# A change to a kernel

A Trainium2 kernel in Tile. Each change is traced through the code before it is run; then its result is given, and at the end why.

## The inputs

From the reference program:

~~~python
D_MODEL = 1024
BATCH = 1
SEQ = 256
DEPTH = 1
HEAD_DIM = 64
SWA_Q_HEADS = 8
SWA_KV_HEADS = 2
SWA_GROUP = SWA_Q_HEADS // SWA_KV_HEADS
WINDOW = 128
FOX_HEADS = 4
MLA_HEADS = 4
MLA_Q_RANK = 256
MLA_KV_RANK = 128
MLA_NOPE_DIM = 64
MLA_ROPE_DIM = 32
MLA_V_DIM = 64
ROPE_THETA = 10000.0
REL_BUCKETS = 32
REL_MAX_DIST = 128
D_FF = 2816
CONV_WIDTH = 3
Q_BLOCK = 128
EPS = 1e-6
NEG_INF = -1e30
SWA_WIDTH = SWA_Q_HEADS * HEAD_DIM
FOX_WIDTH = FOX_HEADS * HEAD_DIM
MLA_WIDTH = MLA_HEADS * MLA_V_DIM
MIX_WIDTH = SWA_WIDTH + FOX_WIDTH + MLA_WIDTH
SWA_COLS = (SWA_Q_HEADS + 2 * SWA_KV_HEADS) * HEAD_DIM
FOX_COLS = 3 * FOX_HEADS * HEAD_DIM + FOX_HEADS
MLA_COLS = MLA_Q_RANK + MLA_KV_RANK + MLA_ROPE_DIM
IN_COLS = SWA_COLS + FOX_COLS + MLA_COLS
MLA_QK_DIM = MLA_NOPE_DIM + MLA_ROPE_DIM
GLA_HEADS = 4
GLA_DK = 64
GLA_DV = 128
GLA_KEY_W = GLA_HEADS * GLA_DK
GLA_VAL_W = GLA_HEADS * GLA_DV
GLA_GATE_RANK = 16
GLA_GATE_NORMALIZER = 16.0
GLA_CHUNK = 64
def setup_inputs(seed=0):
    out = dict(first_inputs(seed))
    for name, value in second_inputs(seed + 1).items():
        if name != "x":
            out[name + "_2"] = value
    return out
def setup_inputs(seed=0):
    import zlib
    import numpy as np
    out = dict(_drawn_inputs(seed))
    spreads = {}
    factors = {'swa_sinks': 3.383,
     'b_alpha_2': 4.084,
     'gla_norm_g_2': 3.243,
     'pool_scale_2': 3.422,
     'b_router_group_2': 17.685,
     'b_router_expert_2': 27.131,
     'norm2_g_2': 2.881}
    for name, (base, spread) in spreads.items():
        noise = np.random.default_rng([zlib.crc32(name.encode()), seed]).standard_normal(out[name].shape)
        drawn = base * np.exp(spread * noise) if base else spread * noise
        out[name] = __import__('jax').numpy.asarray(drawn.astype(out[name].dtype))
    for name, factor in factors.items():
        out[name] = (out[name] * factor).astype(out[name].dtype)
    return out
~~~

## The kernel

This version passes the check below. Parts that the changes do not touch are left out, as marked.

~~~python
from contextlib import ExitStack, nullcontext
import numpy as np
import concourse.bass as bass
import concourse.tile as tile
from concourse import mybir
from concourse._compat import with_exitstack
F32 = mybir.dt.float32
F32R = mybir.dt.float32r
BF16 = mybir.dt.bfloat16
I32 = mybir.dt.int32
ACTF = mybir.ActivationFunctionType
ALU = mybir.AluOpType
# ... lines 13 to 18 left out
def constants():
# ... lines 20 to 34 left out
    oh = np.zeros((32, 384), f)
    ng = np.full((8, 384), NEG, f)
    for col in range(128, 256):
        oh[bucket[255 - col], col] = 1
        ng[:, col] = 0
    c["oh_rel"] = np.ascontiguousarray(np.roll(oh[:, ::-1], -1, 1))
# ... lines 41 to 58 left out
    for g, w in enumerate((2, 4, 8, 16)):
        for tt in range(256):
            lo = max(0, tt - w + 1)
            band[lo:tt + 1, g, tt] = f(1) / f(min(tt + 1, w))
            band[tt, g, tt] -= f(1)
# ... lines 64 to 78 left out
def emit(ctx, tc, I, C, out, dump=None, stop=None):
# ... lines 80 to 101 left out
    def queued():
        return tc.issue_after(line[0].ins) if line[0] else nullcontext()
# ... lines 104 to 119 left out
    def keep_warm(n, first=None):
        if n:
            b = bank()
            if first is not None:
                for _ in range(n):
                    mm(b[:, 0:128], first, first, True, True)
                return
            with tc.issue_after(last_mm[0].ins):
                for _ in range(n):
# ... lines 129 to 131 left out
    def tk(t):
        return slice(t * 128, (t + 1) * 128)
    plan, rings = [], []
    ready = {}
    free = [Slot(ring) for _ in range(NA)]
    def open_ring(st, n, **kw):
        i = len(rings)
        rings.append(i)
        p = st.enter_context(tc.tile_pool(name=f"ring{i}", bufs=n, **kw))
        free.extend(Slot(p) for _ in range(n))
        pump(n)
    def add_load(key, parts, second=(), keep=False):
        plan.append((key, parts, second, keep))
    def pump(n=1):
        rest = []
        for _ in range(n):
# ... lines 148 to 153 left out
            rest.append((key, second))
            while plan and plan[0][0] in ready:
                fill(*plan.pop(0)[:2])
        for r_ in rest:
            fill(*r_)
# ... lines 159 to 165 left out
    def drop(*keys):
        for k in keys:
            free.append(ready.pop(k)[1])
        pump(len(keys))
    turns, own, srcs = [0], [0], [spl, spl, spl, lent]
    def split(views, p=None):
        if p is None:
            p = srcs[turns[0] % len(srcs)]
            turns[0] += 1
        if p is lent:
# ... lines 176 to 179 left out
        else:
            i = own[0] % 3 if p is spl else ""
            own[0] += p is spl
            H, L = [p.tile([128, 1024], F32R, name="w" + q, tag=f"w{q}{i}") for q in "HL"]
        for f_, raw in views:
            hv, lv = f_(H), f_(L)
            act.activation(out=hv, in_=raw, func=ACTF.Copy)
            dve.tensor_tensor(out=lv, in0=raw, in1=hv.bitcast(F32), op=ALU.subtract)
# ... lines 188 to 190 left out
    def split_act(o, src, **kw):
        act.activation(out=o[0], in_=src, func=ACTF.Copy)
        last_low[0] = dve.tensor_tensor(out=o[1], in0=src, in1=o[0].bitcast(F32), op=ALU.subtract)
# ... lines 194 to 203 left out
    def feed(units, side=None, per=1, ahead=3):
        q = []
        n = 0
        for i in range(len(units)):
            while n < len(units) and n <= i + (ahead(i) if callable(ahead) else ahead):
                q.append(units[n][0]())
# ... lines 210 to 212 left out
    def step(side, n=1):
        if side is not None:
            for _ in range(n):
                if next(side, None) is None:
                    return
    def drain(side):
        for _ in side:
            pass
    def rr(*gens):
        gens = list(gens)
        while gens:
            for g_ in list(gens):
                if next(g_, None) is None:
# ... lines 226 to 231 left out
    def then(f):
        return lambda: None, lambda _: f()
# ... lines 234 to 244 left out
    def units_a(key, n, hT, evac, hold=False):
# ... lines 246 to 253 left out
        def mk(i, u):
# ... lines 255 to 259 left out
            def run(HL):
# ... lines 261 to 263 left out
                held.append((i, u, HL))
# ... lines 265 to 270 left out
    def units_rows(keys, aT, ys, tail, spare={}, mid=None, order=()):
        n = 2 * len(keys)
        held = []
        def one(c, t, HL, hfs, last):
            for hf in hfs:
                s_ = slice(hf * 512, (hf + 1) * 512)
                proj_a(ys[t][hf], (HL[0][:, s_], HL[1][:, s_]), aT(c, t), c == 0, last)
        def mk(c):
            def prep():
                HL = split([(lambda t: t[:, :], v3(take(keys[c // 2]), 2, 1024)[:, c % 2, :])],
                           spare.get(c))
# ... lines 282 to 284 left out
            def run(HL):
                one(c, 0, HL, (0, 1), c == n - 1)
                held.append((c, HL))
                if mid and c == n - 1:
                    mid()
                if c < n - tail or c == n - 1:
                    HLs = dict(held)
                    for o_ in c == n - 1 and order or [(c_, (0, 1), c_ == n - 1) for c_, _ in held]:
                        if callable(o_):
                            o_()
                        else:
                            one(o_[0], 1, HLs[o_[0]], o_[1], o_[2])
# ... lines 297 to 299 left out
    last_pow, last_sq, last_v = [None], [None], [None]
# ... lines 301 to 307 left out
    def diag_rows(o, r, n):
        dve.tensor_tensor(out=o, in0=ident[:, None, :].to_broadcast([128, n, 128]),
                          in1=r[:, 0:n, None].to_broadcast([128, n, 128]), op=ALU.mult)
    def rstd_halves(h0, h1, dve_half, by_sqrt=False):
        s = sm.tile([128, 2], F32, name="ssq", tag="ssq")
        j = yp.tile([128, 512], BF16, name="junk", tag="junk")
        act.activation(out=j, in_=h0, func=ACTF.Square, scale=1.0 / 32, accum_out=s[:, 0:1])
# ... lines 315 to 317 left out
        else:
            last_sq[0] = act.activation(out=j, in_=h1, func=ACTF.Square, scale=1.0 / 32, accum_out=s[:, 1:2])
# ... lines 320 to 323 left out
        if by_sqrt:
            act.activation(out=r[:, 1:2], in_=v[:, 0:1], func=ACTF.Sqrt)
            dve.reciprocal(r[:, 2:3], r[:, 1:2])
# ... lines 327 to 347 left out
    def first_norm(t):
        h0, h1 = x[:, t, 0:512], x[:, t, 512:1024]
        r = rstd_halves(h0, h1, t == 0, True)
        for q in range(2):
# ... lines 352 to 356 left out
            for i in range(4):
                k = 4 * q + i
                act.mul(hT[0][:, k, tk(t)], b[:, tk(i)], g_col[:, k:k + 1])
                dve.scalar_tensor_tensor(out=hT[1][:, k, tk(t)], in0=b[:, tk(i)], scalar=g_col[:, k:k + 1],
                                         in1=hT[0][:, k, tk(t)].bitcast(F32), op0=ALU.mult, op1=ALU.subtract)
    def post(y, t, g):
        r = rstd_halves(y[0], y[1], False)
        with tc.issue_after(last_v[0].ins):
# ... lines 365 to 367 left out
        for q in range(2):
            s_ = slice(q * 512, (q + 1) * 512)
            dve.scalar_tensor_tensor(out=x[:, t, s_], in0=y[q], scalar=r[:, 0:1], in1=x[:, t, s_],
# ... lines 371 to 376 left out
    def cload(name, shape, dt=F32, eng=None, p=const):
        t = p.tile(shape, dt, name="c_" + name)
# ... lines 379 to 432 left out
    def branch_loads(j):
        cs = slice(256 * j, 256 * j + 256)
        add_load(("br", j), [(lambda t: v3(t, 8, 256)[:, 0:4, :], wgb[:, :, cs]),
                             (lambda t: v3(t, 8, 256)[:, 4:8, :], wpb[:, :, cs])])
    for j in range(4):
        gate_loads(j)
    for j in range(4):
        branch_loads(j)
    wo2 = I["w_out_2"][0].rearrange("(k p) n -> p k n", p=128)
    for i in range(4):
        add_load(("wo2", i), [(lambda t: v3(t, 2, 1024), wo2[:, 2 * i:2 * i + 2, :])])
    pieces = [(slice(512 * h + a, 512 * h + b), h, slice(a, b))
              for h, a, b in ((0, 0, 512), (1, 0, 256), (1, 256, 512))]
    def gate_up_loads(b):
        whole = b != 2
        for nm in ("w_exp_gate_2", "w_exp_up_2"):
            for e in range(4 * b, 4 * b + 4):
                src = I[nm][0, e].rearrange("(p k) f -> p k f", k=8)
                halves = [[(lambda t, k=k: v3(t, 8, 256)[:, k, :], src[:, k, :])]
                          for k in (slice(0, 4), slice(4, 8))]
                if whole:
                    add_load((nm, e), [(lambda t: v3(t, 8, 256), src)], keep=True)
# ... lines 455 to 461 stand in the diff
                add_load(("ed", e), *[[(lambda t, c=c, s_=s_: v3(t, 2, 1024)[:, c, s_], src[:, c, s_])] for c in rows],
                         keep=True)
    def expert_loads():
        for b in range(8):
            gate_up_loads(b)
            if b:
                down_loads(b - 1)
        down_loads(7)
    expert_loads()
    pump(NA)
    hT = new_hT(hp)
    keep_warm(0, ones)
    for t in range(2):
        first_norm(t)
        keep_warm(0 if t else 4)
    dump("hH", hT[0].bitcast(F32))
    dump("hL", hT[1].bitcast(F32))
    if stop == "hT":
        return
    ap_ctx = ctx.enter_context(ExitStack())
    ab = ap_ctx.enter_context(tc.tile_pool(name="ab", bufs=1))
    sx = ap_ctx.enter_context(tc.tile_pool(name="sx", bufs=2))
# ... lines 484 to 497 left out
    def bias_rows():
# ... lines 499 to 503 left out
        for i in range(2):
            d_ = dsc[:]
            dma(br[i], bass.AP(d_.tensor, d_.offset + 1536 * i, [[1, 128], [384, 4], [1, 256]]), pool)
            r_ = br[i][:]
            dve.tensor_copy(out=bias[:, 4 * i:4 * i + 4, :],
                            in_=bass.AP(r_.tensor, r_.offset + 255, [list(r_.ap[0]), [256, 4], [-1, 256]]))
# ... lines 510 to 527 left out
    def vec(name, i):
        c_ = vrow[name] + i
        return vecs[:, c_:c_ + 1]
    qT, kT = at("qT", [128, 4, 256]), at("kT", [128, 2, 256])
    vf, fz = at("vf", [128, 2, 384]), at("fz", [128, 2, 4])
    def k_evac(ps):
        for g in range(2):
            for r in range(2):
                (act.copy if r else dve.tensor_copy)(kT[64 * r:64 * r + 64, g, :], ps[64 * g:64 * g + 64, :])
    def cols_unit(key, i, c, evac):
        return unit_b((key, i), lambda r: v3(r, 8, 256)[:, :, tk(c)], 8, 128, hT, evac, c == 1)
    def vf_evac(t, ps):
        dve.tensor_tensor(out=fz[:, t, :], in0=ps[:, 384:388], in1=fbB, op=ALU.add)
        act.copy(vf[:, t, :], ps[:, 0:384])
    units = (units_a("vf", 388, hT, vf_evac, True)
             + [unit_b(("sk", 0), lambda r: v3(r, 8, 128), 8, 128, hT, k_evac, True)]
             + [cols_unit("sq", c // 2, c % 2, lambda ps, c=c: act.mul(qT[:, c, :], ps, 0.125)) for c in range(4)])
    feed(units[:6] + [then(bias_rows)] + units[6:])
    b = bank()
    pe.transpose(b[:, 0:vr], vt[0:vr, :], ident[0:vr, 0:vr])
    for i in range(2):
        pe.transpose(b[:, 32 + 88 * i:120 + 88 * i], cv[:, i, :], ident[0:88, 0:88])
    dve.tensor_copy(out=vecs[:, 0:vr], in_=b[:, 0:vr])
    dve.tensor_copy(out=convp.rearrange("p c k -> p (c k)"), in_=b[:, 32:32 + 176])
    with tc.issue_after(last_pow[0].ins):
        g_mix = gain_rows(I["group_norm"])
    dump("vf", vf)
# ... lines 555 to 560 stand in the diff
                           bias=nm[:, i:i + 1], accum_out=l[:, i:i + 1])
            if i % 2:
                yield 1
    def transpose_p(P, kt, eng):
        b = bank()
        for i in range(4):
            pe.transpose(b[:, tk(i)], P[:, i, tk(kt)], ident)
        pt = sx.tile([128, 512], F32, name="pt", tag="pt", bufs=5)
        (act.copy if eng else dve.tensor_copy)(pt, b)
        return pt
# ... lines 571 to 577 stand in the diff
        st = sx.tile([128, 1], F32, name="st1", tag="st1", bufs=4)
        j = yp.tile([128, 512], BF16, name="junk", tag="junk")
        act.activation(out=j[:, 0:w], in_=o[:, 0:w], func=ACTF.Square, accum_out=st, scale=float(w ** -0.5))
        yield 1
        rs = rstd(st, 1)
        g_ = g_mix[c0 // 4][:, 128 * (c0 % 4):128 * (c0 % 4) + w]
        dve.scalar_tensor_tensor(out=o[:, 0:w], in0=o[:, 0:w], scalar=rs[:, 0:1], in1=g_, op0=ALU.mult, op1=ALU.mult)
        b = bank()
        for i in range(nh // 2):
            pe.transpose(b[:, tk(i)], o[:, tk(i)], ident)
        split_act([h[:, c0:c0 + nh // 2, tk(n)] for h in mT], v3(b, nh // 2, 128))
        yield 1
    def swa(n):
        nk = 128 * (n + 1)
        per = 512 // nk
        m, l, nm, es = small("m8"), small("l8"), small("nm8"), small("es8")
        Ss = [s_tile(), s_tile()]
        for c0 in range(0, 4, per):
            bv = [v3(b, per, nk) for b in acc2()]
            for i in range(per):
                c = c0 + i
                for par in range(2):
                    r0 = 64 * par
                    mm(bv[par][:, i, :], qT[r0:r0 + 64, c, tk(n)], kT[r0:r0 + 64, c // 2, 0:nk], True, True)
# ... lines 602 to 608 stand in the diff
        dve.scalar_tensor_tensor(out=nm, in0=m, scalar=-1.0, in1=nsink, op0=ALU.mult, op1=ALU.min)
        dve.tensor_tensor(out=es, in0=nm, in1=nsink, op=ALU.subtract)
        act.activation(out=es, in_=es, func=ACTF.Exp)
        for g in range(2):
            yield from exps(Ss[g], nk, nm[:, 4 * g:4 * g + 4], l[:, 4 * g:4 * g + 4])
        dve.tensor_tensor(out=l, in0=l, in1=es, op=ALU.add)
        ob = bank()
        for g in range(2):
            pts = [transpose_p(Ss[g], kt, (g + kt) % 2) for kt in range(n + 1)]
            yield 1
            for i in range(4):
                h = 4 * g + i
                for kt in range(n + 1):
                    mm(ob[:, 64 * h:64 * h + 64], pts[kt][:, tk(i)], vf[:, kt, 64 * g:64 * g + 64], kt == 0, kt == n)
            yield 1
        yield from finish(n, ob, 0, 8, l)
    def causal(n, score, vsl, c0, mask):
        nk = 128 * (n + 1)
        m, l, nm = small("m8"), small("l8"), small("nm8")
        S = s_tile()
        bv = [v3(b, 2, nk) for b in acc2()]
        for i in range(2):
            score([b[:, i, :] for b in bv], i, n, nk)
# ... lines 632 to 638 stand in the diff
        dve.tensor_scalar(out=nm[:, 0:4], in0=m[:, 0:4], scalar1=-1.0, scalar2=None, op0=ALU.mult)
        yield from exps(S, nk, nm, l)
        pts = [transpose_p(S, kt, (n + kt) % 2) for kt in range(n + 1)]
        yield 1
        ob = bank()
        for h in range(4):
            for kt in range(n + 1):
                mm(ob[:, 64 * h:64 * h + 64], pts[kt][:, tk(h)], vsl(kt, h), kt == 0, kt == n)
        yield 1
        yield from finish(n, ob, c0, 4, l)
    cols = cload("cols", [128, 2], p=ab)
    tl = s_tile()
    tri, lf = tl[:, 0:2], tl[:, 2, 0:8].rearrange("p (t h) -> p t h", t=2)
    dma(tri, C["tri"], pool)
    fqT, fkT = at("fqT", [128, 2, 256]), at("fkT", [128, 2, 256])
    lfr, fm = at("lfr", [128, 2, 2, 4], F32R), at("fm", [128, 4, 384])
    def gates():
        az = sx.tile([128, 2, 4], F32, name="az", tag="az", bufs=1)
        act.activation(out=az, in_=fz, func=ACTF.Abs)
        act.activation(out=az, in_=az, func=ACTF.Exp, scale=-1.0)
        act.activation(out=az, in_=az, func=ACTF.Ln, bias=1.0)
        yield 1
        dve.scalar_tensor_tensor(out=lf, in0=fz, scalar=0.0, in1=az, op0=ALU.min, op1=ALU.subtract)
        trr = v3(sx.tile([128, 512], F32R, name="trr", tag="pt", bufs=5), 2, 256)
        act.activation(out=trr, in_=tri, func=ACTF.Copy)
        split_act([lfr[:, i] for i in range(2)], lf)
        for g in range(2):
            b = bank()
            for h in range(2):
                o = 256 * h
                for t in range(2):
                    for i in range(2):
                        mm(b[:, o + 128 * t:o + 256], lfr[:, i, t, 2 * g + h:2 * g + h + 1].to_broadcast([128, 128]),
                           trr[:, t, 128 * t:256], t == 0 and i == 0, t == 1 and i == 1, skip_group_check=True)
            bv, hs = v3(b, 2, 256), slice(2 * g, 2 * g + 2)
            dve.tensor_tensor(out=fm[:, hs, 128:384], in0=cmask[:, None, :].to_broadcast([128, 2, 256]), in1=bv,
                              op=ALU.subtract)
            dve.tensor_tensor(out=fm[:, hs, 0:128], in0=cmask[:, None, 128:256].to_broadcast([128, 2, 128]),
                              in1=bv[:, :, 0:128], op=ALU.subtract)
# ... lines 678 to 707 left out
    def latents(t, c_):
        st = sx.tile([128, 2], F32, name="st", tag="st")
        j = yp.tile([128, 512], BF16, name="junk", tag="junk")
        act.activation(out=j[:, 0:256], in_=c_[:, 0:256], func=ACTF.Square, accum_out=st[:, 0:1], scale=1.0 / 16)
        act.activation(out=j[:, 256:384], in_=c_[:, 256:384], func=ACTF.Square, accum_out=st[:, 1:2],
                       scale=float(128 ** -0.5))
        rs = rstd(st, 2)
        cn = yp.tile([128, 512], F32, name="xs", tag="xs", bufs=2)
        kr = sx.tile([128, 2, 32], F32, name="kr", tag="kr")
        dve.tensor_tensor(out=kr[:, 0, :], in0=c_[:, 384:416], in1=rk[:, t, 0:32], op=ALU.mult)
        dve.tensor_tensor(out=kr[:, 1, 0:16], in0=c_[:, 400:416], in1=rk[:, t, 32:48], op=ALU.mult)
        dve.tensor_tensor(out=kr[:, 1, 16:32], in0=c_[:, 384:400], in1=rk[:, t, 48:64], op=ALU.mult)
        dve.tensor_tensor(out=cn[:, 384:512].rearrange("p (h c) -> p h c", h=4),
                          in0=kr[:, 0, None, :].to_broadcast([128, 4, 32]),
                          in1=kr[:, 1, None, :].to_broadcast([128, 4, 32]), op=ALU.add)
        yield 1
        act.mul(cn[:, 0:256], c_[:, 0:256], rs[:, 0:1])
        dve.tensor_scalar(out=cn[:, 256:384], in0=c_[:, 256:384], scalar1=rs[:, 1:2], scalar2=None, op0=ALU.mult)
# ... lines 726 to 736 left out
    def expand():
# ... lines 738 to 759 left out
        act.copy(vm, v3(b, 2, 256))
# ... lines 761 to 778 left out
    feed([cols_unit("fq", 0, c, lambda ps, c=c: act.mul(fqT[:, c, :], ps, 0.125)) for c in range(2)]
         + [cols_unit("fk", 0, c, lambda ps, c=c: act.copy(fkT[:, c, :], ps)) for c in range(2)], side, 3)
# ... lines 781 to 794 left out
    def first(t):
        with tc.high_priority():
            steps = post(y2[t], t, g_post)
            next(steps)
            if t:
                with tc.issue_after(low[0].ins):
# ... lines 801 to 819 left out
    def later_loads():
        with tc.issue_after(last_pow[0].ins):
# ... lines 822 to 824 left out
    def conv(i, j, ps):
# ... lines 826 to 829 left out
        act.activation(out=u[:, i, :], in_=ps, func=ACTF.Identity,
# ... lines 831 to 835 left out
        if i == 0:
            act.activation(out=u[:, 0, :], in_=u[:, 0, :], func=ACTF.Gelu_apprx_tanh)
# ... lines 838 to 853 left out
    def gv_prep(c):
# ... lines 855 to 857 left out
        gv_hl.append(HL)
# ... lines 859 to 861 left out
    def first_up(jj, i, kh, t, HL):
# ... lines 863 to 868 left out
        if (i, kh) == (1, 1):
            ut = fx.tile([128, 512], F32, name="ut", tag="u", bufs=4)
            (act.copy if jj % 2 else dve.tensor_copy)(ut, first_u[t, jj])
            first_u[t, jj] = ut
    def first_unit(jj, i, kh):
# ... lines 874 to 881 left out
        def run(HL):
            first_up(jj, i, kh, 0, HL)
            pieces1.append((jj, i, kh, HL))
# ... lines 885 to 902 left out
    for j in range(2 * NS, 22):
        units += [up_unit(0, j), up_unit(1, j)]
        if j == 2 * NS:
            units.append(then(lambda: yd.extend([acc2(), acc2()])))
            units += downs[:j - 2]
        elif j > 2:
            units.append(downs[j - 3])
        if j in (14, 15, 18, 19):
            units.append(then(lambda c=(14, 15, 18, 19).index(j): gv_prep(c)))
# ... lines 912 to 916 left out
    free.append(Slot(lent))
# ... lines 918 to 932 left out
    with tc.issue_after(last_low[0].ins):
# ... lines 934 to 936 left out
    v2_ps.append(gv_run(1))
# ... lines 938 to 947 left out
    for t in range(2):
        (act.copy if t else dve.tensor_copy)(v2[:, t, :], v2_ps[t])
    with tc.issue_after(last_pow[0].ins):
# ... lines 951 to 991 left out
    def r_evac(h, ps):
        sg_ = bm1.tile([128, 2, 256], F32, name="mg", tag="mg", bufs=1)[:, 0]
        act.activation(out=sg_, in_=ps, func=ACTF.Sigmoid)
# ... lines 995 to 997 left out
    def gla():
# ... lines 999 to 1004 left out
        act.activation(out=lt, in_=zv, func=ACTF.Abs)
        act.activation(out=lt, in_=lt, func=ACTF.Exp, scale=-1.0)
        act.activation(out=lt, in_=lt, func=ACTF.Ln, bias=1.0)
        yield 1
        dve.scalar_tensor_tensor(out=la, in0=zv, scalar=0.0, in1=lt, op0=ALU.min, op1=ALU.subtract)
# ... lines 1010 to 1017 left out
        ke = bt("ke", [128, 2, 256])
        for c in range(2):
            for n in range(4):
                act.activation(out=ke[:, c, n * 64:(n + 1) * 64], in_=bv[:, c, n * 64:(n + 1) * 64],
                               func=ACTF.Exp, scale=-1.0, bias=bl[:, c, n:n + 1])
        yield 1
        eb = bt("eb", [128, 2, 256])
        act.activation(out=eb, in_=bv, func=ACTF.Exp)
        dve.tensor_tensor(out=ke, in0=ke, in1=kT2, op=ALU.mult)
        enb = bt("enb", [128, 2, 256], tag="t2b")
        act.activation(out=enb, in_=bv, func=ACTF.Exp, scale=-1.0)
        yield 1
        b = bank()
        for t in range(2):
            for c in range(2):
                o = (t * 2 + c) * 128
                pe.transpose(b[:, o:o + 128], ke[:, c, tk(t)], ident)
        kend = bt("kend", [128, 2, 256], tag="t2a")
        act.copy(kend, v3(b, 2, 256))
# ... lines 1037 to 1041 left out
        for n in range(3):
            t, r0 = n // 2, 64 * (n % 2)
            b = bank()
            for h in range(4):
                mm(b[64 * (h % 2):64 * (h % 2) + 64, tk(h // 2)],
                   kend[r0:r0 + 64, t, h * 64:(h + 1) * 64], v2[r0:r0 + 64, t, tk(h)],
                   True, True, skip_group_check=True)
# ... lines 1049 to 1056 left out
            st_.append(S)
# ... lines 1058 to 1060 left out
        for par in range(2):
# ... lines 1062 to 1069 left out
            dve.copy_predicated(out=sc, mask=gmask[:, None, :].to_broadcast([128, 4, 128]), data=v3(b, 4, 128))
            scs.append(sc)
            yield 1
        sq2 = bt("sq2", [128, 2, 2, 256], tag="t4")
        for par in range(2):
# ... lines 1075 to 1086 left out
            act.activation(out=sq2[:, par], in_=v3(ob, 2, 256), func=ACTF.Square)
# ... lines 1088 to 1099 left out
        for c in range(2):
            for h in (2 * c, 2 * c + 1):
                dve.tensor_tensor(out=rT[:, h, :], in0=oT2[:, h % 2, h // 2, :], in1=rT[:, h, :], op=ALU.mult)
            split_act([o_[:, 2 * c:2 * c + 2, :] for o_ in og], rT[:, 2 * c:2 * c + 2, :])
            yield 1
    pm = [bm1.tile([128, 4, 256], F32R, name="pm" + q) for q in "HL"]
    def pooling():
# ... lines 1107 to 1117 left out
        for q in range(2):
# ... lines 1119 to 1122 left out
            for i in range(2):
# ... lines 1124 to 1126 left out
                dve.scalar_tensor_tensor(out=pm[1][:, g, :], in0=ps, scalar=vec("pool_scale_2", g),
                                         in1=pm[0][:, g, :].bitcast(F32), op0=ALU.mult, op1=ALU.subtract)
# ... lines 1129 to 1133 left out
    def gate_unit(i, m):
        def evac(ps):
            act.activation(out=(mix[m] if i else mix_tile(m))[:, i], in_=ps, func=ACTF.Sigmoid)
# ... lines 1137 to 1156 left out
    def router_loads():
# ... lines 1158 to 1176 left out
        T("rk2", [128, 2, 32])
        T("Wt", [128, 2, 32])
        T("cnt_i", [1, 1], I32)
        for n, shape in (("lg", [128, 2, 36]), ("mx", [128, 2, 2]), ("e4", [128, 2, 4]), ("em", [128, 2, 32]),
                         ("ke", [128, 2, 32]), ("m8", [128, 2, 8]), ("k8", [128, 2, 8]), ("ex", [128, 2, 4]),
                         ("sc", [128, 2, 4]), ("cf", [1, 1])):
            G(n, shape)
        mo["A"] = G("A", [128, 32]).bitcast(BF16).rearrange("p (a b) -> p a b", a=2)
# ... lines 1185 to 1200 left out
        pool.tensor_tensor(out=wrt, in0=wrt, in1=gk[:, :, None].to_broadcast([128, 8, 36]), op=ALU.mult)
    work = []
    def steps(n):
        for _ in range(n):
            for g_ in list(work):
                if next(g_, None) is None:
                    work.remove(g_)
    def with_steps(us, n):
        return [(p_, lambda HL, r_=r_: (r_(HL), steps(n))) for p_, r_ in us]
    def finish_gla():
        for _ in rr(*work):
            pass
        b2_ctx.close()
        with tc.issue_after(last_pow[0].ins):
            router_loads()
        open_ring(ctx, 6, side="right", reuse_waits="tile")
        dump("og", og[0].bitcast(F32))
    r_units, p_units = [r_unit(h) for h in range(4)], units_a("pu", 512, hT, lambda t, b: (act.copy if t else dve.tensor_copy)(up[:, t, :], b))
    gates = [gate_unit(i, m) for m in range(8) for i in range(2)]
    units = with_steps([alpha_unit()], 0) + [then(lambda: work.append(gla()))]
    units += with_steps([qk_unit("gk", kT2, 1.0, 0), qk_unit("gk", kT2, 1.0, 1), qk_unit("gq", qT2, 0.125, 0),
                         qk_unit("gq", qT2, 0.125, 1)], 1)
    units += with_steps(r_units, 1) + with_steps(p_units, 1)
    units += [then(lambda: work.append(pooling()))] + with_steps(gates[:8], 1) + [then(finish_gla)] + gates[8:]
    units.append(then(lambda: (free.extend([Slot(hp2), Slot(hp2)]), pump(2))))
    units += [branch_unit(m) for m in range(8)]
    y2 = [acc2(), acc2()]
    xHL = []
    def switch():
# ... lines 1230 to 1249 stand in the diff
        b = bank()
# ... lines 1251 to 1257 stand in the diff
        for i in range(4):
            k = 4 * hf + i
            mm(lgb[t][:, 0:36], xTs[t, hf][:, tk(i)], mo["wrt"][:, k, :], k == 0, k == 7)
    def scale_logits(t):
        r = rstd_halves(x[:, t, 0:512], x[:, t, 512:1024], False)
        stt(R["lg"][:, t], lgb[t][:, 0:36], r[:, 0:1], mo["brt"], ALU.mult, ALU.add)
# ... lines 1264 to 1270 stand in the diff
        gm, gf = R["mx"][:, t, 0:1], R["mx"][:, t, 1:2]
        top(gm, G)
        stt(e4, G, gm, R["rev"][:, 4:8], ALU.is_ge, ALU.mult)
        top(gf, e4)
        dve.tensor_scalar(out=e4, in0=e4, scalar1=gf, scalar2=-3e38, op0=ALU.is_lt, op1=ALU.mult)
        tt(v3(em, 4, 8), e4[:, :, None].to_broadcast(bc), L, ALU.add)
        dve.max(out=m8, in_=em)
# ... lines 1278 to 1284 stand in the diff
                                  yp.tile([128, 1024], F32R, name="wL", tag="yg"))},
                     order=[(4, (0,), False), (4, (1,), False), (6, (0,), False), lambda: (turn(0, 0), turn(0, 1)), (5, (0,), False), (7, (0,), True), (6, (1,), False), lambda: (logits(0, 0), logits(0, 1), scale_logits(0), choose(0)), lambda: turn(1, 0), (5, (1,), False), (7, (1,), True), lambda: logits(1, 0)])
    feed(units + [then(switch)] + wu_)
    rs, rk2, Wt, cnt_i = mo["rs"], mo["rk2"], mo["Wt"], mo["cnt_i"]
    rev, iota, strib, onesb, g2, gf8 = (mo[n] for n in ("rev", "iota", "strib", "onesb", "g2", "gf8"))
    A = mo["A"]
    rb = []
    def rank(t):
        b = bank()
        if t:
            mm(b[:, 0:32], onesb, A[:, 0, :], True, False)
        mm(b[:, 0:32], strib, A[:, t, :], t == 0, True)
        stt(rk2[:, t], A[:, t], -1000.0, b[:, 0:32], ALU.mult, ALU.add)
        if t:
            for t_ in range(2):
                mm(b[0:1, 64:96], onesb[:, 0:1], A[:, t_, :], t_ == 0, t_ == 1)
            rb.append(b)
    def count(b):
        cf = R["cf"]
        top(cf, b[0:1, 64:96])
        dve.tensor_scalar(out=cf, in0=cf, scalar1=31.0, scalar2=1.0 / 32, op0=ALU.add, op1=ALU.mult)
        dve.tensor_scalar(out=cf, in0=cf, scalar1=-0.499, scalar2=None, op0=ALU.add)
        dve.tensor_copy(out=cnt_i, in_=cf)
    def weights():
        mx, ex, sc = R["mx"], R["ex"], R["sc"]
        tt(ex, R["lg"][:, :, 0:4], mx[:, :, 0:1].to_broadcast([128, 2, 4]), ALU.subtract)
        tt(sc[:, :, 0:1], R["m8"][:, :, 1:2], R["m8"][:, :, 0:1], ALU.subtract)
        act.activation(out=ex, in_=ex, func=ACTF.Exp)
        act.activation(out=sc[:, :, 0:1], in_=sc[:, :, 0:1], func=ACTF.Exp)
        table("silu_and_others")
        dve.tensor_reduce(out=sc[:, :, 1:2], in_=ex, axis=AX.X, op=ALU.add)
        stt(sc[:, :, 2:3], sc[:, :, 0:1], 1.0, sc[:, :, 1:2], ALU.add, ALU.mult)
        dve.reciprocal(sc[:, :, 2:3], sc[:, :, 2:3])
        tt(sc[:, :, 3:4], sc[:, :, 2:3], sc[:, :, 0:1], ALU.mult)
        for t in range(2):
            ke, k8 = R["ke"][:, t], R["k8"][:, t]
            for o, i in ((Wt[:, t], 0), (R["em"][:, t], 1)):
# ... lines 1322 to 1343 stand in the diff
                for i in range(2):
                    act.mul(xg[1][:, 2 * q + i, :], bv[:, i, 1], g2[:, 2 * q + i:2 * q + i + 1])
        if half:
            hots(0)
            for q in range(4):
# ... lines 1349 to 1356 stand in the diff
            for q in range(4):
                part(0, q)
                part(1, q)
        return xg, oh
    def back(et, b_, oh):
        sw = et.tile([128, 2, 4, 32], F32, name="sw", tag="a", bufs=1)
        oh = oh[:, :, 4 * (b_ % 2):4 * (b_ % 2) + 4, :]
        for t in range(2):
            wv = Wt[:, t, 4 * b_:4 * b_ + 4]
            tt(sw[:, t], oh[:, t].bitcast(F32), wv[:, :, None].to_broadcast([128, 4, 32]), ALU.mult)
        b = bank()
        for t in range(2):
            flip(b[:, tk(t)], sw[:, t].rearrange("p e r -> p (e r)"))
        for t in range(2):
            mm(b[:, 256:258], oh[:, t].rearrange("p e r -> p (e r)"), rs[:, t], t == 0, t == 1, skip_group_check=True)
        ohT = et.tile([128, 256], F32R, name="ohT", tag="ohT", bufs=2)
        wsl = et.tile([128, 2], F32, name="wsl", tag="wsl")
        dve.tensor_reduce(out=wsl[:, 1:2], in_=b[:, 256:258], axis=AX.X, op=ALU.add)
        dve.tensor_scalar(out=ohT, in0=b[:, 0:256], scalar1=0.0, scalar2=None, op0=ALU.is_gt)
        dve.tensor_reduce(out=wsl[:, 0:1], in_=b[:, 0:256], axis=AX.X, op=ALU.add)
        return ohT, wsl[:, 0:1], wsl[:, 1:2]
    def final_start():
        slots = free.pop(0), free.pop(0)
        g, z = (s_.take() for s_ in slots)
        for q in range(2):
            b = bank()
            for k in range(4):
                c_ = 4 * q + k
                mm(b[:, tk(k)], ident[0:8, c_:c_ + 1].to_broadcast([8, 128]), gf8, True, True)
            act.copy(g[:, q * 512:(q + 1) * 512], b)
        return slots, g, v3(z, 2, 1024), sm.tile([128, 2, 4], F32, name="s4", tag="s4")
    def final_piece(st, ys, i):
        _, g, z, s4 = st
        s_, hf, o_ = pieces[i]
        for t in range(2):
            src = ys[t][hf][:, o_]
            if i == 2 and t == 1:
                zp = z[:, t, s_]
                dve.tensor_copy(out=zp, in_=src)
                dve.tensor_tensor_reduce(out=g[:, 1024:1024 + o_.stop - o_.start], in0=zp, in1=zp, op0=ALU.mult,
                                         op1=ALU.add, scale=1.0 / 1024, scalar=0.0, accum_out=s4[:, t, i:i + 1])
            else:
                act.activation(out=g[:, 1536:1536 + o_.stop - o_.start], in_=src,
                               func=ACTF.Square, scale=1.0 / 32, accum_out=s4[:, t, i:i + 1])
            if i < 2:
                tt(z[:, t, s_], src, g[:, s_], ALU.mult)
    def final(st):
        slots, g, z, s4 = st
        s2 = sm.tile([128, 2], F32, name="ssq", tag="ssq")
        dve.tensor_reduce(out=s2, in_=s4[:, :, 0:3], axis=AX.X, op=ALU.add)
        r = rstd(s2, 2)
        s_, hf, o_ = pieces[2]
        with tc.issue_after(last_v[0].ins):
            for t in range(2):
                tt(z[:, t, s_], z[:, t, s_] if t else ys[t][hf][:, o_], g[:, s_], ALU.mult)
        for q, t in ((0, 0), (0, 1), (1, 0), (1, 1)):
            zq = z[:, t, q * 512:(q + 1) * 512]
            if (q, t) == (0, 1):
                act.mul(zq, zq, r[:, t:t + 1])
            else:
# ... lines 1417 to 1424 stand in the diff
            identr = et.tile([128, 128], F32R, name="identr", bufs=1)
            dve.tensor_copy(out=identr, in_=ident)
        def gates(b_):
            xg, oh = nxt[0][b_ % 2], nxt[1]
            gu = bank()
            for i, nm in enumerate(("w_exp_gate_2", "w_exp_up_2")):
                raws = [v3(take((nm, 4 * b_ + c)), 8, 256) for c in range(4)]
                for k in range(8):
                    for c in range(4):
                        mm(gu[32 * c:32 * c + 32, i * 256:(i + 1) * 256], xg[:, k, 32 * c:32 * c + 32],
                           raws[c][:, k, :], k == 0, k == 7, skip_group_check=True)
# ... lines 1436 to 1452 stand in the diff
                flip(b[:, tk(c)], a.rearrange("p (f c) -> p c f", c=2)[:, c, :])
            aT_ = et.tile([128, 2, 128], F32, name="aT_", tag="aT_", bufs=1)
            dve.tensor_copy(out=aT_, in_=v3(b, 2, 128))
            return aT_
        def down(b_, aT_, ohT, wsl):
            raws = [v3(take(("ed", 4 * b_ + c)), 2, 1024) for c in range(4)]
            yp_ = []
            def sums(i):
                s_, hf, o_ = pieces[i]
# ... lines 1462 to 1485 stand in the diff
        line[0] = last_mm[0]
        for b_ in range(8):
# ... lines 1488 to 1506 stand in the diff
    def second_half():
# ... lines 1508 to 1513 stand in the diff
            count(rb[0])
    last = [ctx.enter_context(tc.tile_pool(name=f"last{i}", bufs=1, reuse_waits="tile")) for i in range(5)]
    free.extend(Slot(p_) for p_ in last)
    free.append(Slot(xp))
# ... lines 1518 to 1524 stand in the diff
    with tc.For_i(1, nwin, 1):
        dve.tensor_scalar(out=rk2, in0=rk2, scalar1=-32.0, scalar2=None, op0=ALU.add)
        expert_loads()
        slot = free.pop(0)
        prev = v3(slot.take(), 4, 512)
        for i in range(4):
            dve.tensor_copy(out=prev[:, i], in_=ys[i // 2][i % 2])
        pump(len(free))
        st = experts(et, ys, prev=prev)
        final(st)
_INS = [
    "x", "attn_pre_norm", "w_in", "forget_bias", "swa_sinks", "rel_bias", "q_latent_norm", "w_uq",
    "kv_latent_norm", "w_ukv", "group_norm", "w_out", "attn_post_norm", "ffn_pre_norm", "w_up",
    "conv_w", "conv_b", "w_down", "ffn_post_norm", "norm1_g_2", "w_in_2", "w_alpha_up_2",
    "b_alpha_2", "gla_norm_g_2", "w_gla_branch_2", "pool_w_2", "pool_scale_2", "w_pool_branch_2",
    "w_out_2", "norm2_g_2", "w_router_group_2", "b_router_group_2", "w_router_expert_2",
    "b_router_expert_2", "w_exp_gate_2", "w_exp_up_2", "w_exp_down_2", "norm_f_g_2",
]
def kernel(**inputs):
# ... lines 1544 to 1551 left out
    ins = {n: dram(n, inputs[n]) for n in _INS}
    cst = {n: dram("const_" + n, a) for n, a in constants().items()}
    out = nc.dram_tensor("out_0_dram", (1, 256, 1024), F32, kind="ExternalOutput").ap()
    with tile.TileContext(nc) as tc:
        emit(tc, ins, cst, out)
    r = _run(nc, [arrays], core_ids=[0])
    return r.results[0]["out_0_dram"]
~~~

## The check

Each version is built for the chip and then run in the instruction-level simulator with its race detector on. The run must end, and the outputs must be finite and agree with the reference within bounds. A version can fail by a data race, a semaphore race, a deadlock, NaN or inf, wrong values, a read of memory that it has not written, or a refusal by the build. The simulator fills memory that was never written with NaN and refuses most reads of bytes that still belong to an earlier tile. Tile gives a tile its slot at its first write; tiles of one tag take their slots in the order in which the code first writes them, while other ready work may be reordered; a deadlock over slots is found when the kernel is built.

## Change 1, to the kernel above

~~~diff
--- before.py
+++ after.py
@@ -455,7 +455,7 @@
                 else:
                     add_load((nm, e), *halves, keep=True)
     def down_loads(b):
-        for s_ in [p_[0] for p_ in pieces] if b == 7 else [slice(0, 1024)]:
+        for s_ in {6: [slice(0, 512), slice(512, 1024)], 7: [p_[0] for p_ in pieces]}.get(b, [slice(0, 1024)]):
             for e in range(4 * b, 4 * b + 4):
                 src = I["w_exp_down_2"][0, e].rearrange("(p c) n -> p c n", c=2)
                 rows = [slice(0, 1), slice(1, 2)] if b == 1 else [slice(0, 2)]
@@ -555,6 +555,7 @@
     cmask = cload("cmask", [128, 256], p=ab)
     def small(name):
         return sx.tile([128, 8], F32, name=name, tag=name, bufs=6)
+    last_red = [None]
     def exps(S, nk, nm, l):
         for i in range(4):
             act.activation(out=S[:, i, :nk], in_=S[:, i, :nk], func=ACTF.Exp,
@@ -571,7 +572,8 @@
     def finish(n, ob, c0, nh, l):
         w = 64 * nh
         r_ = small("r8")
-        dve.reciprocal(r_[:, 0:nh], l[:, 0:nh])
+        with tc.issue_after(last_red[0].ins):
+            dve.reciprocal(r_[:, 0:nh], l[:, 0:nh])
         o = sx.tile([128, 512], F32, name="o", tag="o")
         dve.tensor_tensor(out=v3(o, nh, 64), in0=v3(ob, nh, 64),
                           in1=r_[:, 0:nh, None].to_broadcast([128, nh, 64]), op=ALU.mult)
@@ -602,7 +604,7 @@
             for par in range(2):
                 for i in range(per):
                     h = 2 * (c0 + i) + par
-                    dve.tensor_tensor_reduce(
+                    last_red[0] = dve.tensor_tensor_reduce(
                         out=Ss[h // 4][:, h % 4, 0:nk], in0=bv[par][:, i, :], in1=bias[:, h, 256 - nk:256],
                         op0=ALU.add, op1=ALU.max, scale=1.0, scalar=-3e38, accum_out=m[:, h:h + 1])
                 yield 1
@@ -632,7 +634,7 @@
         for par in range(2):
             for i in range(2):
                 h = 2 * i + par
-                dve.tensor_tensor_reduce(
+                last_red[0] = dve.tensor_tensor_reduce(
                     out=S[:, h, 0:nk], in0=bv[par][:, i, :], in1=mask(h, n),
                     op0=ALU.add, op1=ALU.max, scale=1.0, scalar=-3e38, accum_out=m[:, h:h + 1])
             yield 1
@@ -1230,20 +1232,24 @@
         h_ctx.close()
         xh = ctx.enter_context(tc.tile_pool(name="xh", bufs=1, side="right", reuse_waits="tile"))
         xHL.extend(xh.tile([128, 2, 8, 128], F32R, name="x" + q) for q in "HL")
-    def split_x(t):
-        xH, xL = xHL
-        xv = x[:, t].rearrange("p (d k) -> p k d", k=8)
-        act.activation(out=xH[:, t], in_=xv, func=ACTF.Copy)
-        tt(xL[:, t], xv, xH[:, t].bitcast(F32), ALU.subtract)
+    def x_halves(t, hf):
+        ds = slice(64 * hf, 64 * hf + 64)
+        return [x[:, t, 512 * hf:512 * hf + 512].rearrange("p (d k) -> p k d", k=8)] + [x_[:, t, :, ds] for x_ in xHL]
+    def split_high(t, hf):
+        xv, xH, _ = x_halves(t, hf)
+        act.activation(out=xH, in_=xv, func=ACTF.Copy)
+    def split_low(t, hf):
+        xv, xH, xL = x_halves(t, hf)
+        tt(xL, xv, xH.bitcast(F32), ALU.subtract)
     R = mo
     def tt(o, a, c_, op):
-        dve.tensor_tensor(out=o, in0=a, in1=c_, op=op)
+        return dve.tensor_tensor(out=o, in0=a, in1=c_, op=op)
     def stt(o, a, sc, b, op0, op1):
         return dve.scalar_tensor_tensor(out=o, in0=a, scalar=sc, in1=b, op0=op0, op1=op1)
     def top(o, n):
         dve.tensor_reduce(out=o, in_=n, axis=AX.X, op=ALU.max)
     bc = [128, 4, 8]
-    lgb, xTs = {}, {}
+    lgb, xTs, last_xs = {}, {}, {}
     def turn(t, hf):
         s_ = slice(hf * 512, (hf + 1) * 512)
         tt(x[:, t, s_], x[:, t, s_], y2[t][hf], ALU.add)
@@ -1251,7 +1257,7 @@
         for i in range(4):
             last_mm[0] = pe.transpose(b[:, tk(i)], x[:, t, 512 * hf + 128 * i:512 * hf + 128 * i + 128], ident)
         xTs[t, hf] = yp.tile([128, 512], F32, name="xs", tag="xs", bufs=2)
-        (act.copy if hf else dve.tensor_copy)(xTs[t, hf], b)
+        last_xs[hf] = (act.copy if hf else dve.tensor_copy)(xTs[t, hf], b)
     def logits(t, hf):
         if hf == 0:
             lgb[t] = bank()
@@ -1264,7 +1270,14 @@
         rs_ = R["rs"][:, t]
         act.activation(out=rs_[:, 0:1], in_=r[:, 0:1], func=ACTF.Copy)
         tt(rs_[:, 1:2], r[:, 0:1], rs_[:, 0:1].bitcast(F32), ALU.subtract)
-        split_x(t)
+        if t == 0:
+            with tc.issue_after(last_xs[1].ins):
+                for hf in range(2):
+                    split_high(0, hf)
+            with tc.issue_after(last_xs[0].ins):
+                for hf in range(2):
+                    split_low(0, hf)
+    last_pick = [None]
     def choose(t):
         G, L = R["lg"][:, t, 0:4], R["lg"][:, t, 4:36].rearrange("p (g e) -> p g e", g=4)
         e4, em, ke, m8, k8 = (R[n][:, t] for n in ("e4", "em", "ke", "m8", "k8"))
@@ -1278,7 +1291,7 @@
         stt(v3(ke, 4, 8), v3(em, 4, 8), m8[:, 1:2], R["rev"][:, None, :].to_broadcast(bc), ALU.is_ge, ALU.mult)
         stt(ke, em, m8[:, 1:2], ke, ALU.is_gt, ALU.add)
         dve.max(out=k8, in_=ke)
-        dve.tensor_scalar(out=R["A"][:, t], in0=ke, scalar1=k8[:, 1:2], scalar2=None, op0=ALU.is_ge)
+        last_pick[0] = dve.tensor_scalar(out=R["A"][:, t], in0=ke, scalar1=k8[:, 1:2], scalar2=None, op0=ALU.is_ge)
     wu_ = units_rows([("wo2", i) for i in range(4)],
                      lambda c, t: (mix[c][:, 0, tk(t)], mix[c][:, 1, tk(t)]), y2, 4,
                      {5: lambda: (gb.tile([128, 1024], F32R, name="wH", tag="gain"),
@@ -1322,22 +1335,22 @@
                 dve.tensor_scalar(out=o, in0=ke, scalar1=k8[:, i:i + 1], scalar2=sc[:, t, 2 + i:3 + i],
                                   op0=ALU.is_equal, op1=ALU.mult)
             tt(Wt[:, t], Wt[:, t], R["em"][:, t], ALU.add)
-    def gather(et, p_, half=None):
+    def gather(et, p_, half=None, late=None):
         oh = et.tile([128, 2, 8, 32], F32R, name="oh", tag="oh", bufs=1)
         xg = [gb.tile([128, 8, 128], F32, name="xg", tag="gain") for _ in range(2)]
         bq = {}
         def hots(t):
-            tt(oh[:, t], rk2[:, t, 8 * p_:8 * p_ + 8, None].to_broadcast([128, 8, 32]),
+            last_pick[0] = tt(oh[:, t], rk2[:, t, 8 * p_:8 * p_ + 8, None].to_broadcast([128, 8, 32]),
                iota[:, None, :].to_broadcast([128, 8, 32]), ALU.is_equal)
-        def part(t, q):
+        def part(t, q, js=(0, 1)):
             if t == 0:
                 bq[q] = bank()
             for i in range(2):
-                for j in range(2):
+                for j in js:
                     mm(bq[q][:, i * 256:(i + 1) * 256], xHL[j][:, t, 2 * q + i, :],
                        oh[:, t].rearrange("p e r -> p (e r)"),
                        t == 0 and i == 0 and j == 0, t == 1 and j == 1, skip_group_check=True)
-            if t:
+            if t and 1 in js:
                 bv = bq[q].rearrange("p (k b s) -> p k b s", k=2, b=2)
                 ks = slice(2 * q, 2 * q + 2)
                 tt(xg[0][:, ks, :], bv[:, :, 0], g2[:, ks, None].to_broadcast([128, 2, 128]), ALU.mult)
@@ -1349,8 +1362,10 @@
                 part(0, q)
             half()
             hots(1)
-            for q in range(4):
-                part(1, q)
+            late()
+            for js in ((0,), (1,)):
+                for q in range(4):
+                    part(1, q, js)
         else:
             hots(0)
             hots(1)
@@ -1417,8 +1432,8 @@
                 dve.tensor_scalar(out=zq, in0=zq, scalar1=r[:, t:t + 1], scalar2=None, op0=ALU.mult)
             dma(out[0, tk(t), q * 512:(q + 1) * 512], zq, act if (q, t) == (0, 1) else sp)
         free.extend(slots)
-    def experts(et, ys, hook=None, prev=None, half=None):
-        nxt = gather(et, 0, half)
+    def experts(et, ys, hook=None, prev=None, half=None, late=None):
+        nxt = gather(et, 0, half, late)
         if hook:
             hook()
         if prev is None:
@@ -1436,17 +1451,20 @@
                 drop(*[(nm, 4 * b_ + c) for c in range(4)])
                 if i == 0:
                     ohT, wsl, rsl = back(et, b_, oh)
+                    if b_ == 7:
+                        st.append(final_start())
             a = et.tile([128, 256], F32, name="a", tag="a", bufs=1)
             act.activation(out=a, in_=gu[:, 0:256], func=ACTF.Silu, scale=rsl)
             stt(a, gu[:, 256:512], rsl, a, ALU.mult, ALU.mult)
-            if b_ == 0 and prev is None:
+            if b_ == 4 and prev is None:
                 for t in range(2):
                     for hf in range(2):
                         for xp_ in xHL:
                             mm(ys[t][hf].rearrange("p (d k) -> p d k", k=8), identr,
                                xp_[:, t].rearrange("p k d -> p d k")[:, 64 * hf:64 * hf + 64, :],
-                               xp_ is xHL[0], False, skip_group_check=True)
+                               False, False, skip_group_check=True)
             return a, ohT, wsl
+        st = []
         def turned(a):
             b = bank()
             for c in range(2):
@@ -1462,24 +1480,25 @@
                 for t in range(2):
                     for j in range(2):
                         mm(ys[t][hf][:, o_], ohT[:, tk(t)], yp_[i][:, j, 0:o_.stop - o_.start],
-                           b_ == 0 and o_.start == 0 and prev is not None and j == 0, b_ == 7 and j == 1, skip_group_check=True)
+                           b_ == 0 and o_.start == 0 and j == 0, b_ == 7 and j == 1, skip_group_check=True)
                     if b_ == 7 and prev is not None:
                         tt(ys[t][hf][:, o_], ys[t][hf][:, o_], prev[:, 2 * t + hf, o_], ALU.add)
                 if b_ == 7:
-                    final_piece(st, ys, i)
+                    final_piece(st[0], ys, i)
             for i, (s_, hf, o_) in enumerate(pieces):
                 db = bank()[:, o_]
                 for cc in range(2):
                     for c in range(4):
                         mm(db[32 * c:32 * c + 32, :], aT_[:, cc, 32 * c:32 * c + 32], raws[c][:, cc, s_],
                            cc == 0, cc == 1, skip_group_check=True)
-                if i:
-                    sums(i - 1)
+                if i == 2:
+                    sums(0)
                 n = o_.stop - o_.start
                 y = et.tile([128, 2, 256 if i == 1 else 512], F32R, name="y", tag=f"y{i % 2}", bufs=1)
                 yp_.append(y)
                 act.mul(y[:, 0, 0:n], db, wsl)
                 stt(y[:, 1, 0:n], db, wsl, y[:, 0, 0:n].bitcast(F32), ALU.mult, ALU.subtract)
+            sums(1)
             sums(2)
             drop(*[("ed", 4 * b_ + c) for c in range(4)])
         held = None
@@ -1488,19 +1507,19 @@
             a, ohT, wsl = gates(b_)
             if b_ % 2 and b_ < 7:
                 nxt = gather(et, b_ // 2 + 1)
-            if b_ == 7:
-                st = final_start()
             if held:
                 down(b_ - 1, *held)
             held = turned(a), ohT, wsl
         down(7, *held)
         line[0] = None
-        return st
+        return st[0]
     turn(1, 1)
     keep_warm(3)
     logits(1, 1)
     keep_warm(0)
     scale_logits(1)
+    with tc.issue_after(last_sq[0].ins):
+        split_high(1, 1)
     rank(0)
     dense.close()
     dump("x3", x)
@@ -1508,6 +1527,9 @@
         choose(1)
         rank(1)
         keep_warm(0)
+    def late():
+        with tc.issue_after(last_pick[0].ins):
+            split_low(1, 1)
     def after_gather():
         with tc.issue_after(last_v[0].ins):
             weights()
@@ -1518,7 +1540,7 @@
     pump(len(last) + 1)
     et = ctx.enter_context(tc.tile_pool(name="et", bufs=2, reuse_waits="tile"))
     ys = [acc2(), acc2()]
-    st = experts(et, ys, after_gather, half=second_half)
+    st = experts(et, ys, after_gather, half=second_half, late=late)
     dump("Wt", Wt)
     nwin = nc.values_load(cnt_i[0:1, 0:1], min_val=1, max_val=8)
     final(st)
~~~

### Trace

1. The hunks in order.
 - `down_loads`: block 6 now loads in two column halves, under the same `("ed", e)` keys.
 - `exps`/`finish`/`swa`/`causal`: a `last_red` cell, and a same-engine edge in front of the reciprocal in `finish`.
 - `split_x` is removed. `x_halves`, `split_high` and `split_low` replace it, writing half of the 128 d-columns of `xH`/`xL` per call. `tt` now returns its instruction.
 - `turn`: records `last_xs[hf]`.
 - `scale_logits`: calls the splits only for `t == 0`.
 - `choose`: records `last_pick`.
 - `gather`: gains `late` and a `js` loop over the four open PSUM banks `bq[q]`.
 - `experts`: gains `late`; `final_start` moves into `gates(7)`; the identity matmuls move from block 0 to block 4 with start False; `sums` is re-timed; the start flag loses its `prev` condition.
 - Tail: adds `split_high(1, 1)` and `late()` with `split_low(1, 1)`.

2. `down_loads(6)`: the entry order is halves 0:512 for e = 24..27, then halves 512:1024 for e = 24..27. Could a second half take a new slot? `pump` runs `while plan and plan[0][0] in ready: fill(*plan.pop(0)[:2])`, so once key ("ed", 27) is ready, the four following entries fill slots that already exist. Block 7 uses this same shape with three pieces. The four keys are dropped only at the end of `down(6)`. The beginning of `pump` is left out, so no slot count is made.

3. `last_red[0]`: could it be None when `finish` reads `.ins`? `swa` reduces into `m` with `last_red[0] = dve.tensor_tensor_reduce(...)` well before its `yield from finish(...)`, and `causal` likewise. Whichever generator reaches `finish` first has already set it. The edge points from a DVE reduce traced earlier to a later DVE reciprocal, so it goes forward in program order and, slots apart, closes no cycle.

4. Start flags on `ys`. Each `acc2()` appears to give two accumulators, and `ys[t][hf]` is indexed at 512 fp32 columns, one bank. In `down(0)`, piece 0 starts `ys[t][0]`, and piece 1 (columns 0:256, `o_.start == 0`) starts `ys[t][1]`. Piece 2 (columns 256:512) has no start; its bits were cleared by piece 1's start, because the Trainium skill's PSUM page says the first matmul clears the bits of the whole 2 KiB bank on the quadrants written. So it overwrites and then adds.
 `gates(4)` is traced after `down(2)` (at b_ = 3) and before `down(3)`, so the identity matmuls with `False, False` add to set bits. No later start occurs, since the start needs `b_ == 0`. The residual therefore survives.
 For the loop body, `prev` is not None, the identity part is skipped, and the start is the same as before.

5. `sums` timing: `y0` serves i = 0 and i = 2, `y1` serves i = 1, each with bufs 1. At i = 2, `sums(0)` is traced before the new `y0` tile is written, so its readers precede the reuse. `sums(1)` reads `y1`, which nothing overwrites until the next block. `final_piece(st[0], ...)` runs only at `b_ == 7` within `down(7)`, after `gates(7)` has appended `st`. `st = []` stands after the `def gates`, but before any call of it, so the closure is bound.

6. `gather` with `half`: `part(0, q)` for q = 0..3 does i = 0, 1 and j = 0, 1 with start at i = j = 0. Then `part(1, q, (0,))` for four q adds the high part without evacuating (`1 in js` is false), and `part(1, q, (1,))` adds the low part with stop and evacuates. Each bank is started once. The three later `gather` calls use the default js, which equals the old order.
 `late()` follows `hots(1)`, so `last_pick[0]` is the `hots(1)` compare on DVE, and `split_low`'s `tt` is also on DVE. The edge is forward.

7. Who writes `xH`/`xL`? The tile shape is [128, 2, 8, 128]: t, k, d. `x_halves(t, hf)` takes `x_[:, t, :, 64*hf:64*hf+64]`; the source 512 columns rearranged with k = 8 give [8, 64], so the shapes match. The removed `split_x(t)` wrote `xH[:, t]` and `xL[:, t]` whole, for t = 0 from `scale_logits(0)` and for t = 1 from `scale_logits(1)`. The new calls are:
 - (0, 0) high and low: in `scale_logits(0)`.
 - (0, 1) high and low: in `scale_logits(0)`.
 - (1, 1) high: after `scale_logits(1)`, `split_high(1, 1)`.
 - (1, 1) low: in `late()`, `split_low(1, 1)`.
 - (1, 0): to be located.

8. Is (1, 0) written anywhere else? `scale_logits(1)` skips the branch, because of `if t == 0:`. The `order` list that runs in `units_rows` has `lambda: turn(1, 0)` and `lambda: logits(1, 0)`, with no split; that line is unchanged. `turn` writes x, a bank and `xs`; `logits` writes `lgb`. `second_half` has `choose(1)`, `rank(1)`, `keep_warm(0)`. `after_gather` has `weights` and `count`. Lines left out cannot call `split_high` or `split_low`, as those names are new with this diff and every altered line is printed. `xHL` is created in `switch` just before, so no earlier code can fill it. Thus `xH[:, 1, :, 0:64]` and `xL[:, 1, :, 0:64]` have no writer.

9. Is that region read? `part(1, q, (0,))` with q = 0, i = 0 issues `mm(bq[0][:, 0:256], xHL[0][:, 1, 0, :], ...)`. The stationary operand is 128 columns, d = 0..127, of which 0..63 are unwritten. The same holds for all q and i, then for `xHL[1]` in the second js pass. The identity matmuls in `gates(4)` also read `xp_[:, 1, ...][:, 0:64, :]` for hf = 0. The pool `xh` is opened after `h_ctx.close()` with `reuse_waits="tile"`, so the bytes are either never-written NaN or what an earlier tile left. Either way the first PE read touches bytes this tile has not written, with certainty and on every schedule.

10. Remaining places. The t = 0 splits: the high ones are ACT behind `last_xs[1]` (`act.copy`), the low ones DVE behind `last_xs[0]` (`dve.tensor_copy`). Each edge stays on its own engine; the values were stored by `turn(0, *)`. `last_sq[0]` before `split_high(1, 1)` was last set by an activation in a square whose branch is partly left out; the anchor is ACT either way. Operands are SBUF fp32 or F32R, legal for both engines.

11. Weighing: the PSUM starts, `y` reuse and the edges close. The half (t = 1, hf = 0) of both x splits lost its writer with `split_x(1)`, and the first gather's t = 1 matmuls read it. The forecast is a stop at that read, as uninitialised or stale memory, before any output could turn NaN.

Verdict before the run: it reads memory that it has not written, or goes out of bounds (chance of passing: 3 in 100).

### Result

The version read memory that it had not written, or went out of bounds.

~~~text
RuntimeError: Attempt to read data for sbuf tensor xH_5073 (id: 688) accessed memory that's potentially conflicting with
  - ogL_3674 (line 999, id: 524)
~~~

## Trying a fix

Steps 7 to 9 found this fault. The message's `xH_5073` is the high half in `xHL`; `ogL_3674` is the earlier tile whose bytes the unwritten part still holds. A repair must supply `split_high(1, 0)` and `split_low(1, 0)` before `gather`.

~~~diff
--- before.py
+++ after.py
@@ -1520,5 +1520,7 @@
     scale_logits(1)
     with tc.issue_after(last_sq[0].ins):
-        split_high(1, 1)
+        for hf in range(2):
+            split_high(1, hf)
+    split_low(1, 0)
     rank(0)
     dense.close()
~~~

Every half of `xH` and `xL` now has a writer traced before its first reader: `turn(1, 0)` stands in the `order` list, and the two calls follow it. The patch takes no tile, bank or slot. Both high copies sit behind the ScalarE square, and the low one is a plain VectorE subtract. The remaining risk is a fault that the early stop hid, such as the moved identity matmuls or the earlier `final_start`; their start flags and buffers recount correctly. Chance of passing: 88 in 100.

The patched version passed the check.

The run confirms that the `(1, 0)` halves were the missing ones and that the rest passes with them; no chip ran the patched version. The patch cures the fault. "before `gather`" asks too much: `late()`, inside `gather`, precedes the first read of the low part for t = 1 too. What is given up is that `split_low(1, 0)` now stands ahead of `choose(1)`. That the "buffers recount correctly" rests partly on left-out lines.

## Why change 1 failed

A tile filled by parts needs, for most reads, a writer for each part that the read covers; the checker tracks bytes, so a written neighbour half does not vouch for the other. Before the change `split_x(t)`, called from `scale_logits` for both t, wrote both tiles whole. A chip would be harmed as well: by the code, the gather and the identity matmuls into `ys` would use leftover data in half of token block 1 (not run).

The trace in hindsight. The forecast was right, by the real cause; steps 7 to 9 decided it. The result settles step 9's alternative of NaN or an earlier tile's leftovers in favour of the leftovers. Step 4's place for the identity matmuls, after `down(2)` and before `down(3)`, holds when recounted from the loop. Step 2 left the slot count to unprinted lines of `pump`, step 4 guessed the shape of `acc2()`, and step 10 left part of `last_sq`'s branch unseen; the patched version keeps those lines, so the check accepts them.

To carry over. When one call that writes a whole tile is split into calls per half, list every (index, half) pair and find a writer for each before the first read that covers it.
